# A change to a kernel

A Trainium2 kernel in raw Bass. Each change is traced through the code before it is run; then its result is given, and at the end why.

## The inputs

From the reference program:

~~~python
D_MODEL = 1024
BATCH = 1
SEQ = 512
DEPTH = 1
D_FF = 2816
D_PLE = 256
D_GMLP = D_MODEL
N_SGU_GROUPS = 4
CHUNK = 128
D_POOL = D_MODEL
POOL_WINDOWS = (2, 4, 8, 16)
N_POOL_GROUPS = len(POOL_WINDOWS)
D_IN = 2 * D_GMLP + D_POOL + 2 * D_MODEL
EPS = 1e-6
PLE_DIM = 256
D_MIX = D_MODEL
HEAD_DIM = 64
RMS_EPS = 1e-6
CONV_W = D_MIX // 4
CONV_K = 3
NSA_HEADS = 6
NSA_KV_HEADS = 2
NSA_GROUP = NSA_HEADS // NSA_KV_HEADS
NSA_W = NSA_HEADS * HEAD_DIM
NSA_KV_W = NSA_KV_HEADS * HEAD_DIM
CMP_BLOCK = 32
CMP_STRIDE = 16
SLC_BLOCK = 64
SLC_TOPK = 16
WIN = 512
Q_BLOCK = 128
FORCE_SCORE = 1e4
DIL_PAIRS = ((128, 1), (512, 4), (2048, 16))
DIL_HEADS_PER_PAIR = 2
DIL_HEADS = DIL_HEADS_PER_PAIR * len(DIL_PAIRS)
DIL_W = DIL_HEADS * HEAD_DIM
DIL_BLOCK = 128
IN_SIZES = ((CONV_W,) * 4
            + (NSA_W,) + (NSA_KV_W,) * 6
            + (NSA_HEADS * 3, NSA_W)
            + (DIL_W,) * 4)
D_IN_2 = sum(IN_SIZES)
_drawn_inputs = setup_inputs
def setup_inputs(seed=0):
    out = dict(first_inputs(seed))
    for name, value in second_inputs(seed + 1).items():
        if name != "x":
            out[name + "_2"] = value
    return out
def setup_inputs(seed=0):
    import zlib
    import numpy as np
    out = dict(_drawn_inputs(seed))
    spreads = {}
    factors = {'ffn1_pre_g': 4.346,
     'ffn1_post_g': 6.114,
     'mix_pre_g': 3.965,
     'sgu_norm_g': 23.774,
     'sgu_b': 8.0,
     'pool_scale': 6.094,
     'mix_post_g': 4.649,
     'ffn2_pre_g': 7.28,
     'ffn2_post_g': 8.0,
     'ple_pre_g': 8.0,
     'ple_post_g': 5.193,
     'norm_mix_2': 3.697,
     'conv_b_2': 34.098,
     'cmp_pe_2': 3.257,
     'p_2': 4.297,
     'w_ple_gate_2': 6.116,
     'w_ple_proj_2': 4.275}
    for name, (base, spread) in spreads.items():
        noise = np.random.default_rng([zlib.crc32(name.encode()), seed]).standard_normal(out[name].shape)
        drawn = base * np.exp(spread * noise) if base else spread * noise
        out[name] = __import__('jax').numpy.asarray(drawn.astype(out[name].dtype))
    for name, factor in factors.items():
        out[name] = (out[name] * factor).astype(out[name].dtype)
    return out
~~~

## The kernel

This version passes the check below. Parts that the changes do not touch are left out, as marked.

~~~python
from contextlib import ExitStack
import concourse.bass as bass
from concourse import mybir
F32 = mybir.dt.float32
F32R = mybir.dt.float32r
BF16 = mybir.dt.bfloat16
ALU = mybir.AluOpType
ACT = mybir.ActivationFunctionType
AX = mybir.AxisListType.X
T = 512
D = 1024
FF = 2816
KD = D // 128
NEG = -1.0e30
EPS = 1e-6
NRAW = 3
NSPLIT = 3
AHEAD = 2
# ... lines 19 to 21 left out
class Queue:
    def __init__(self, sem):
        self.sem, self.count, self.items, self.met = sem, 0, [], {}
    def put(self, make, *after, inc=True):
        waits = []
        for tok in flat(after):
            key = tok[0].name
            if self.met.get(key, 0) < tok[1]:
                self.met[key] = tok[1]
                waits.append(tok)
        self.items.append((waits, make, self.sem if inc else None))
# ... lines 33 to 36 left out
    def run(self, eng):
        for waits, make, sem in self.items:
# ... lines 39 to 41 left out
            if sem is not None:
# ... lines 43 to 51 left out
def now(*toks):
    last = {}
    for s, v in flat(toks):
        if s.name not in last or last[s.name][1] < v:
            last[s.name] = (s, v)
    return list(last.values())
class Ring:
    def __init__(self, aps):
        self.aps, self.free, self.at = aps, [[] for _ in aps], 0
    def take(self):
        i = self.at % len(self.aps)
        self.at += 1
        return i, self.aps[i], self.free[i]
class Operand:
    def __init__(self, hi, lo, first=0):
        self.hi, self.lo, self.first = hi, lo, first
# ... lines 68 to 73 stand in the diff
        def sem(name):
            return ctx.enter_context(nc.semaphore(name))
        base, top = 16512, 229344
        place = {"at": base}
        def at(name, shape, dt, offset):
            return nc.alloc_sbuf_tensor_at(name, shape, dt, offset=offset)
# ... lines 80 to 88 left out
        h, _ = sb("h", [128, KD, T], F32)
        xh, _ = sb("xh", [128, KD, T], F32R)
        xl, _ = sb("xl", [128, KD, T], F32R)
# ... lines 92 to 96 left out
        raw, _ = sb("raw", [128, NRAW, 1024], F32)
        whi, _ = sb("whi", [128, NSPLIT, 1024], F32R)
        wlo, _ = sb("wlo", [128, NSPLIT, 1024], F32R)
        act_t, _ = sb("act_t", [128, 4, T], F32)
        tmp_t, _ = sb("tmp_t", [128, 4, T], F32)
        sq_t, _ = sb("sq_t", [128, 2, T], F32)
        rpre, _ = sb("rpre", [128, T], F32)
        rtok, _ = sb("rtok", [128, 4], F32)
        m_o = place["at"]
        place["at"] += 12 * 1024
        vnt, _ = sb("vnt", [128, 4, 256], F32)
        ident, _ = sb("ident", [128, 128], F32)
        identb, _ = sb("identb", [128, 128], BF16)
        ones, _ = sb("ones", [128, 128], F32)
        cols, _ = sb("cols", [128, 104], F32)
        half, _ = sb("half", [128, 16], F32)
        mcaus, _ = sb("mcaus", [128, 128], BF16)
        mband, _ = sb("mband", [128, 2, 128], BF16)
        md4, _ = sb("md4", [128, 2, 128], BF16)
        md16, _ = sb("md16", [128, 2, 128], BF16)
        mcmp, _ = sb("mcmp", [128, 4, 31], F32)
        eps, _ = sb("eps", [128, 1], F32)
        inv, _ = sb("inv", [128, 16], F32)
        gates, _ = sb("gates", [128, 4, 18], F32)
        mv, _ = sb("mv", [128, 4, 2], F32)
        bnst, _ = sb("bnst", [128, 4, 2, 6], F32)
        lnr, _ = sb("lnr", [128, 4], F32)
# ... lines 124 to 127 left out
        emb = at("emb", [128, 4, T], F32, ah_o)
# ... lines 129 to 136 left out
        dq = at("dq", [128, 3, T], F32, bh_o + 14336)
# ... lines 138 to 157 left out
        G = [ctx.enter_context(nc.psum_tensor(f"G{i}", [128, T], F32)) for i in range(4)]
        X = [ctx.enter_context(nc.psum_tensor(f"X{i}", [128, T], F32)) for i in range(4)]
        gfree = [[] for _ in range(4)]
        xfree = [[] for _ in range(4)]
        pe, dve, sca, pool, sp = (Queue(sem(n)) for n in ("s_pe", "s_dve", "s_act", "s_pool", "s_sp"))
# ... lines 163 to 165 left out
        def load(q, dst, src, *after, waits=1):
            n_sem[0] += 1
            s = sem(f"s_ld{n_sem[0]}")
            q.put(lambda e: e.dma_start(dst, src).then_inc(s, 16), *after, inc=False)
            return (s, 16)
        def mm(o, lhs, rhs, start, stop, *after, inc=False):
            return pe.put(lambda e: e.matmul(o, lhs, rhs, start=start, stop=stop), *after, inc=inc)
        def tr(o, i, idn, *after, inc=False):
            return pe.put(lambda e: e.transpose(o, i, idn), *after, inc=inc)
        def act(o, i, fn, *after, **kw):
            return sca.put(lambda e: e.activation(o, i, fn, **kw), *after)
        def copy(q, o, i, *after):
            if q is sca:
                return act(o, i, ACT.Copy, *after)
            return q.put(lambda e: e.tensor_copy(o, i), *after)
        def tt(q, o, i0, i1, op, *after):
            return q.put(lambda e: e.tensor_tensor(o, i0, i1, op), *after)
        def stt(o, i0, s, i1, op0, op1, *after):
            return dve.put(lambda e: e.scalar_tensor_tensor(o, i0, s, i1, op0, op1), *after)
        def ts(q, o, i, s1, s2, op0, op1, *after):
            if s2 is None:
                return q.put(lambda e: e.tensor_scalar(o, i, s1, None, op0), *after)
            return q.put(lambda e: e.tensor_scalar(o, i, s1, s2, op0, op1), *after)
        def red(o, i, op, *after, **kw):
            return dve.put(lambda e: e.tensor_reduce(o, i, AX, op, **kw), *after)
        def rec(o, i, *after):
            return dve.put(lambda e: e.reciprocal(o, i), *after)
        acts = Ring([act_t[:, i, :] for i in range(4)])
        tmps = Ring([tmp_t[:, i, :] for i in range(4)])
        sqs = Ring([sq_t[:, i, :] for i in range(2)])
        units = []
        split_done, pe_done = [], []
# ... lines 198 to 200 left out
        def add_units(pieces_of, nk, wid):
            first = len(units)
# ... lines 203 to 205 left out
        def plain(w, parts, row0=0):
# ... lines 207 to 214 left out
        def send(j):
            pieces, nk, wid = units[j]
            s = j % NRAW
            after = split_done[j - NRAW] if j >= NRAW else []
            v = raw[:, s, 0:nk * wid].rearrange("p (k c) -> p k c", k=nk)
            for p0, p1, k0, n, o, c, src in pieces:
                dst = v[p0:p1, k0:k0 + n, o:o + c] if o is not None else c(v[p0:p1, k0])
                sp.put(lambda e, dst=dst, src=src: e.dma_start(dst, src).then_inc(raw_sem[s], 16), after, inc=False)
                raw_count[s] += 16
            raw_tok.append((raw_sem[s], raw_count[s]))
        def split(j):
            pieces, nk, wid = units[j]
            n = nk * wid
            r, d = j % NRAW, j % NSPLIT
            used = pe_done[j - NSPLIT] if j >= NSPLIT else None
            hi = act(whi[:, d, 0:n], raw[:, r, 0:n], ACT.Copy, raw_tok[j], used)
# ... lines 231 to 241 stand in the diff
                try:
                    next(background[0])
                    return
                except StopIteration:
                    background.pop(0)
# ... lines 247 to 284 stand in the diff
        at_bank = [0]
        def gemm_tile(n):
            b = at_bank[0] % 2
            at_bank[0] += 1
            ahead(n)
            d = n % NSPLIT
            for k in range(KD):
                for wi, xi in ((0, 0), (0, 1), (1, 0)):
                    w, x = (whi, wlo)[wi][:, d, k * 128:(k + 1) * 128], (XO.hi, XO.lo)[xi][:, k, :]
                    s, e = k == 0 and wi + xi == 0, k == KD - 1 and wi == 1
                    t = mm(G[b][:, :], w, x, s, e, split_done[n], XO.ready[k], gfree[b] if s else None, inc=e)
                if k % 2:
                    pump()
            pe_done.append(t)
# ... lines 299 to 301 left out
        def split_tile(i, t, tok, x, k):
            hi = act(x.hi[:, k, :], t, ACT.Copy, tok, x.war[k])
            lo = tt(dve, x.lo[:, k, :], t, x.hi[:, k, :].bitcast(F32), ALU.subtract, hi, x.war[k])
# ... lines 305 to 307 left out
        XO, AO, BO = Operand(xh, xl), Operand(ah, al), Operand(bh, bl)
        PO = Operand(bh, bl, 4)
        A = a
        plan = {}
        def ffn_units(name, wg, wu, wd):
            for hf, (g0, g1) in enumerate(((0, 6), (6, 11))):
# ... lines 314 to 320 left out
                for c in range(2):
                    plan[name, "dn", hf, c] = add_units(plain(wd, [(c * 512, c * 512 + 512)], g0 * 256),
                                                        2 * (g1 - g0), 512)
        def two(name, w, nk, c0=0):
            for c in range(2):
                plan[name, c] = add_units(plain(w, [(c0 + c * 512, c0 + c * 512 + 512)]), nk, 512)
        def inter(names):
            for c in range(2):
                for name, w, nk, c0 in names:
                    plan[name, c] = add_units(plain(w, [(c0 + c * 512, c0 + c * 512 + 512)]), nk, 512)
        ffn_units("ffn1", A["ffn1_w_gate"][0], A["ffn1_w_up"][0], A["ffn1_w_down"][0])
        win = A["w_in"][0]
        two("v", win, KD, D)
        two("u", win, KD, 0)
        two("c", win, KD, 2 * D)
        inter([("ga", win, KD, 3 * D), ("oa", A["w_out_a"][0], KD, 0)])
# ... lines 337 to 343 stand in the diff
        for name, parts in (("dq", [(2578, 2962)]), ("dk", [(2962, 3346)]), ("dv", [(3346, 3730)]),
                            ("vg", [(1792, 1920), (2048, 2194)])):
            plan[name] = add_units(plain(w2, parts), KD, sum(c1 - c0 for c0, c1 in parts))
        def column(*parts):
            o, got = 0, []
            for c0, c1 in parts:
                got.append((0, 128, 0, KD, o, c1 - c0, w2[:, c0:c1].rearrange("(k p) c -> p k c", p=128)))
                o += c1 - c0
            units.append((got, KD, 128))
            return len(units) - 1
# ... lines 354 to 394 left out
        def col(name, m):
            return cols[:, colat[name] + m:colat[name] + m + 1]
# ... lines 397 to 399 left out
        k_ones = pool.put(lambda e: e.memset(ones[:, :], 1.0))
        k_eps = pool.put(lambda e: e.memset(eps[:, :], EPS))
        k_g = tr(X[2][:, 0:8], grow, ident[0:8, 0:8], g_tok, k_id, inc=True)
        k_cols = copy(dve, cols[:, 0:8], X[2][:, 0:8], k_g)
        xfree[2] = [k_cols]
        tmps.free[3] = [k_g]
        def lo(k):
            XO.ready[k] = [stt(XO.lo[:, k, :], h[:, k, :], col("ffn1_pre_g", k), XO.hi[:, k, :].bitcast(F32), ALU.mult,
                               ALU.subtract, XO.ready[k])]
        h_tok = [None] * KD
        for k in range(KD):
            b = (0, 1)[k % 2]
            for i in range(4):
                t = tr(X[b][:, i * 128:(i + 1) * 128], xrow[:, i, k * 128:(k + 1) * 128], ident[:, :],
                       x_tok[k // 2], k_id, xfree[b], inc=(i == 3))
            h_tok[k] = copy(dve, h[:, k, :], X[b][:, :], t)
            xfree[b] = [h_tok[k]]
            XO.ready[k] = [act(XO.hi[:, k, :], h[:, k, :], ACT.Copy, h_tok[k], k_cols, scale=col("ffn1_pre_g", k))]
            if k:
                lo(k - 1)
            if k in (1, 3, 5):
                split(k // 2)
        lo(KD - 1)
        f_tok = [[t] for _ in range(KD)]
        hs = [h[:, m, :] for m in range(KD)]
        fs = [f[:, m, :] for m in range(KD)]
        def sqrt_soon():
# ... lines 427 to 433 stand in the diff
                    self.k_acc = act(self.acc, tile, ACT.Square, tok, fr)
                    return
                i, s, fr = sqs.take()
# ... lines 437 to 541 stand in the diff
                        gfree[p] = [k]
                        k1 = act(s, s, ACT.Silu, k)
                        i, t, fr = tmps.take()
                        k = tt(dve, t, G[2 + p][:, :], rpre[:, :], ALU.mult, done[2 + p], fr)
                        gfree[2 + p] = [k]
                        k = tt(pool, t, t, s, ALU.mult, k1, k)
                        acts.free[si] = [k]
                        split_tile(i, t, k, *hid(2 * (g - g0) + p))
# ... lines 550 to 578 stand in the diff
                for k in range(self.n):
                    (self.p if k < 8 else self.q).war[k % 8] = self.war[k]
        class Pair:
            def __init__(self, p, q):
                self.p, self.q = p, q
            def __getitem__(self, at):
                return self.p[at] if at[1] < 8 else self.q[:, at[1] - 8, :]
        k_idb = k_inv = k_mc = k_mb = k_md = k_cm = k_half = k_wst = sgb_t = pw_t = None
        def prepare():
            nonlocal k_idb, k_inv, k_mc, k_mb, k_md, k_cm, k_half, k_wst, sgb_t, pw_t, k_cols
            ti, rows, fr = tmps.take()
# ... lines 590 to 607 left out
            k_cols = copy(dve, cols[:, :], X[2][:, 0:104], k_g)
            xfree[2] = [k_cols]
            tmps.free[ti] = [k_g]
            k_half = [ts(dve, half[:, 8 * n:8 * n + 8], cols[:, colat[w]:colat[w] + 8], 0.5, None, ALU.mult, None,
# ... lines 612 to 630 left out
            for n, (d, md) in enumerate(((4, md4), (16, md16))):
# ... lines 632 to 637 left out
                kp = mm(X[3][:, n * 128:n * 128 + 128], oh, oh, True, True, ko, inc=True)
                mt = scr[:, 0, 128 + n * 128:256 + n * 128]
                kd = ts(dve, mt, X[3][:, n * 128:n * 128 + 128], -1.0, -NEG, ALU.add, ALU.mult, kp)
                k0 = copy(pool, md[:, 0, :], mt, kd)
                k_md.append(pool.put(lambda e, md=md, mt=mt: e.affine_select(
                    out=md[:, 1, :], in_=mt, pattern=[[-1, 128]], channel_multiplier=1, **keep), kd))
                xfree[3] = [kd]
            for k in range(4):
                BO.war[k] = now(t, k_md, k_cm, kp)
            yield
        background.append(prepare())
        st = ffn("ffn1", first_stats(), 0, "mix_pre_g", pumps=(3,))
# ... lines 650 to 656 stand in the diff
                gfree[i] = [v_tok[i][c]]
                k_bn = dve.put(lambda e, i=i, c=c, v=v: e.bn_stats(bnst[:, i, c, :], v), v_tok[i][c])
        rtok_free[0] = now(rtok_free, v_tok)
        for i in range(4):
            k_ag = dve.put(lambda e, i=i: e.bn_aggr(mv[:, i, :], bnst[:, i, :, :]), k_bn)
        k = act(lnr[:, :], mv[:, :, 1], ACT.Sqrt, k_ag, k_eps, bias=eps[:, 0:1])
        k_lr = rec(lnr[:, :], lnr[:, :], k)
        for i in range(4):
            k_ln[i] = ts(dve, vtok[:, i, :], vtok[:, i, :], mv[:, i, 0:1], lnr[:, i:i + 1], ALU.subtract, ALU.mult,
                         k_lr, v_tok[i])
        def sgu(j, si, u, k_u):
# ... lines 668 to 671 left out
            ti, s, fr = tmps.take()
# ... lines 673 to 682 left out
        for c in range(2):
            done = gemm(plan["u", c], XO, 4, pumps=(1, 3))
            drain_background()
            for m in range(4):
                j = 4 * c + m
                si, u, fr = acts.take()
# ... lines 689 to 691 left out
        def pooled(gi):
# ... lines 693 to 698 left out
            for n in range(2):
                di = 2 * gi + n
                ti, s, fr = tmps.take()
# ... lines 702 to 710 left out
        def windows(c):
            for m in range(4):
# ... lines 713 to 715 left out
                lo, src, k = 0, cpad[:, m, :], [k_c[m], k_csum[0]]
# ... lines 717 to 727 left out
            if c:
                k_cend.append(k4)
            yield
        for c in range(2):
            done = gemm(plan["c", c], XO, 4, pumps=(1, 3))
            drain_background()
            if c == 0:
                k_pad = pool.put(lambda e: e.memset(cpad[:, :, 0:16], 0.0), k_sgu)
                k_c = [k_pad] * 4
            for m in range(4):
                k_c[m] = tt(dve, cpad[:, m, 16:528], G[m][:, :], rpre[:, :], ALU.mult, st.k, done[m], k_c[m], k_sgu)
                gfree[m] = [k_c[m]]
# ... lines 740 to 775 stand in the diff
        def use_a(j, ps, s, toks):
            y_tok[j] = tt(dve, fs[j], ps, s, ALU.mult, toks, k_cend, k_sgu)
            return y_tok[j]
        def use_b(j, ps, s, toks):
            ti, t, fr = tmps.take()
            k0 = tt(dve, t, ps, s, ALU.mult, toks, fr)
            k = tt(pool, t, t, fs[j], ALU.add, k0, y_tok[j])
            f_tok[j] = [k]
            tmps.free[ti] = None
            later.append(lambda: split_tile(ti, t, k, AO, j))
# ... lines 786 to 802 stand in the diff
                    t = tr(X[3][:, i * 128:(i + 1) * 128], prow[:, i, k * 128:(k + 1) * 128], ident[:, :],
                           k_p, xfree[3], inc=(i == 3))
                ti, s, fr = tmps.take()
                kc = copy(dve, s, X[3][:, :], t, fr)
                xfree[3] = [kc]
                PO.war[4 + k] = now(*after)
                split_tile(ti, s, kc, PO, 4 + k)
                yield
# ... lines 811 to 837 stand in the diff
            for m, d in enumerate(dst):
                got.append(stt(d, G[m][:, :], scale[m] if scale else 1.0, rpre[:, :], ALU.mult, ALU.mult, st.k, done[m],
# ... lines 840 to 846 stand in the diff
        k_dv = []
        for i in range(4):
            k_dv.append(act(dv[:, i, :], G[i][:, 0:384], ACT.Copy, done[i], k_b2, st.rt, scale=rtok[:, i:i + 1]))
            gfree[i] = [k_dv[i]]
        ptrs = Ring([ptr[:, i, :] for i in range(3)])
        prbs = Ring([prb[:, i, :] for i in range(4)])
        for r_ in (ptrs, prbs):
            r_.free = [now(f_tok) for _ in r_.aps]
        n_stat = [0]
        k_stat = [pool.put(lambda e: e.memset(stat[:, :], 0.0), f_tok)]
# ... lines 857 to 861 left out
        class Bank:
            def __init__(self, ap, free, i):
                self.ap, self.of, self.i = ap, free, i
# ... lines 865 to 877 left out
        def qk(q, k, k0, i, masks, nm, den, *after):
# ... lines 879 to 882 left out
            for mi, (o, mw, m) in enumerate(masks):
                t = mm(bank.ap[:, o:o + mw], identb[:, :], m, False, mi == len(masks) - 1,
                       k_idb, k_mc, k_mb, k_md, inc=(mi == len(masks) - 1))
# ... lines 886 to 890 left out
        def turn_p(pi, p, nb, k, q):
            bank = turn("t", t_banks)
            for b in range(nb):
                t = tr(bank.ap[:, b * 128:(b + 1) * 128], p[:, b * 128:(b + 1) * 128], ident[:, :], k, bank.free,
                       inc=(b == nb - 1))
            prbs.free[pi] = [t]
            ti, o, fr = ptrs.take()
# ... lines 898 to 1112 left out
        done = gemm(plan["vg"], XO, 4, by_token=True, pumps=(1, 3))
# ... lines 1114 to 1118 left out
        rtok_free[0] = now(rtok_free, k_dv, k_v, k_gt)
# ... lines 1120 to 1127 left out
        for (name, m), n in tiles_in:
# ... lines 1129 to 1139 left out
            elif name == "h":
                u, cv = cac[:, m, :], ccv[:, m, :]
                w = lambda n, m=m: cols[:, colat["conv_w_2"] + 2 * n + m:colat["conv_w_2"] + 2 * n + m + 1]
                si, s, fr = acts.take()
# ... lines 1144 to 1150 left out
            else:
                si, s, fr = acts.take()
                kept[name, m] = (si, s, store_tile(n, s, fr))
                acts.free[si] = [kept[name, m][2]]
            for last_tile, other, first in ((("z", 1), "h", 0), (("dz", 2), None, 5)):
                if (name, m) == last_tile:
# ... lines 1157 to 1159 left out
                    for j, ((si, s, _), k) in enumerate(sil):
                        ti, t, fr = tmps.take()
# ... lines 1162 to 1165 left out
        drain_background()
# ... lines 1167 to 1169 left out
        for c in range(2):
            done = gemm(plan["out2", c], AO, 4, pumps=(3,) if c else (), ks=out2_k)
            for m in range(4):
                j = 4 * c + m
                h_tok[j] = tt(dve, hs[j], G[m][:, :], hs[j], ALU.add, done[m], h_tok[j])
                gfree[m] = [h_tok[j]]
                split_tile(None, hs[j], h_tok[j], XO, j)
        drain_background()
        k_att = now(f_tok, ptrs.free, prbs.free)
        class Final(Sums):
            def __init__(self):
                Sums.__init__(self)
                self.gained = []
            def tile(self, j):
                if j < 4:
                    self.gather(hs[j], h_tok[j])
                else:
                    self.add(hs[j], h_tok[j], j == KD - 1, sqs if j < 6 else acts)
# ... lines 1188 to 1194 stand in the diff
            k0 = tt(dve, t, ps, s, ALU.mult, tk, fr)
            h_tok[j] = tt(dve if j > 5 else pool, hs[j], hs[j], t, ALU.add, k0, h_tok[j], XO.ready[j])
            tmps.free[ti] = [h_tok[j]]
            last.tile(j)
            return k0
        gated("pg2", "pp2", PO, use_p2, None, hooks=({}, last.hooks()), soon=True)
        last.factor()
        orow = out[0].rearrange("(i p) c -> p i c", p=128)
        banks = [(X[1], xfree, 1), (X[2], xfree, 2), (X[3], xfree, 3)] + [(G[i], gfree, i) for i in range(4)]
        for n in range(8):
            hf, i = n // 4, n % 4
# ... lines 1206 to 1215 left out
            sp.put(lambda e, i=i, hf=hf, r=r: e.dma_start(orow[:, i, hf * 512:hf * 512 + 512], r).then_inc(s_out, 16), k,
                   inc=False)
# ... lines 1218 to 1240 left out
def kernel(**inputs):
# ... lines 1242 to 1252 left out
    for i, (shape, dtype) in enumerate(_OUTS):
        dt = _mybir.dt.from_np(_np.dtype(dtype))
        outs.append(nc.dram_tensor(f"out_{i}_dram", shape, dt, kind="ExternalOutput").ap())
# ... lines 1256 to 1258 left out
~~~

## The check

Each version is built for the chip and then run in the instruction-level simulator with its race detector on. The run must end, and the outputs must be finite and agree with the reference within bounds. A version can fail by a data race, a semaphore race, a deadlock, NaN or inf, wrong values, a read of memory that it has not written, or a refusal by the build. The simulator fills memory that was never written with NaN and refuses most reads of bytes that still belong to an earlier tile.

## Change 1, to the kernel above

~~~diff
--- before.py
+++ after.py
@@ -68,6 +68,7 @@
         n = hi.shape[1]
         self.ready = [[] for _ in range(n)]
         self.war = [[] for _ in range(n)]
+        self.part = [[None, None] for _ in range(n)]
 def two_blocks(nc, a, out):
     ctx = ExitStack()
     with ctx:
@@ -231,11 +232,13 @@
             lo = tt(dve, wlo[:, d, 0:n], raw[:, r, 0:n], whi[:, d, 0:n].bitcast(F32), ALU.subtract, hi, raw_tok[j], used)
             split_done.append([hi, lo])
         def ahead(n):
-            while len(split_done) <= min(n + AHEAD, len(units) - 1):
+            while len(split_done) <= min(n + AHEAD, len(units) - 1) and len(split_done) - NSPLIT < len(pe_done):
                 while sent[0] <= min(len(split_done) + NRAW - 1, len(units) - 1):
                     send(sent[0])
                     sent[0] += 1
                 split(len(split_done))
+        def ahead_one():
+            ahead(len(split_done) - AHEAD)
         background = []
         def pump():
             while background:
@@ -247,38 +250,60 @@
         def drain_background():
             while background:
                 pump()
-        def gemm(group, x, tiles, by_token=False, order=None, pumps=(), hooks=None, ks=None):
+        halves = (0, 1)
+        def packed(m, hf):
+            return 2 * hf + m // 2, G[2 * hf + m // 2][:, 256 * (m % 2):256 * (m % 2) + 256]
+        def gemm(group, x, tiles, by_token=False, order=None, pumps=(), hooks=None, ks=None, steps=None, parts=None):
             first, nk, wid = group
             done = [None] * tiles
             order = order or list(range(tiles))
-            for u in range(0, nk, 2):
-                n = first + u // 2
-                ahead(n)
+            steps = steps or [(ui, None) for ui in range((nk + 1) // 2)]
+            for si, (ui, hf) in enumerate(steps):
+                u, n = 2 * ui, first + ui
+                if hf is None:
+                    ahead(n)
+                else:
+                    while len(split_done) <= n:
+                        ahead_one()
                 d = n % NSPLIT
                 kn = min(2, nk - u)
+                ms = [m for m in order if m // 2 == hf] if by_token and hf is not None else order
+                cs = slice(0, T) if by_token or hf is None else slice(256 * hf, 256 * hf + 256)
                 tok = None
-                for ti, m in enumerate(order):
-                    for kk in range(kn):
+                for ti, m in enumerate(ms):
+                    for kk, th in [(kk, th) for th in (halves if parts is not None and hf is None else (hf,))
+                                   for kk in range(kn)]:
                         k = ks[u + kk] if ks else u + kk
                         wv = [w[:, d, kk * wid:(kk + 1) * wid] for w in (whi, wlo)]
                         xv = [v[:, x.first + k, :] for v in (x.hi, x.lo)]
+                        ready = x.ready[x.first + k] if hf is None else x.part[x.first + k][hf]
                         for wi, xi in ((0, 0), (0, 1), (1, 0)):
+                            s, e = u + kk == 0 and wi + xi == 0, u + kk == nk - 1 and wi == 1
+                            b = m
+                            lhs, rhs = None if by_token else wv[wi][:, m * 128:(m + 1) * 128], xv[xi]
                             if by_token:
-                                o, lhs, rhs = G[m][:, 0:wid], xv[xi][:, m * 128:(m + 1) * 128], wv[wi]
+                                o, lhs, rhs = G[m][:, 0:wid], rhs[:, m * 128:(m + 1) * 128], wv[wi]
+                            elif parts is not None:
+                                b, o = packed(m, th)
+                                rhs = rhs[:, 256 * th:256 * th + 256]
+                                begin, stop = s and m % 2 == 0, e and m % 2 == 1
                             else:
-                                lhs = wv[wi][:, m * 128:(m + 1) * 128]
-                                o, rhs = G[m][:, :], xv[xi]
-                            s, e = u + kk == 0 and wi + xi == 0, u + kk == nk - 1 and wi == 1
-                            inc = (kk == kn - 1 and wi == 1) and (u + kk == nk - 1 or ti == tiles - 1)
-                            tok = mm(o, lhs, rhs, s, e, split_done[n], x.ready[x.first + k],
-                                     gfree[m] if s else None, inc=inc)
+                                o, rhs = G[m][:, cs], rhs[:, cs]
+                            if parts is None:
+                                begin, stop = s and (by_token or not hf), e and (by_token or hf is None)
+                            inc = (kk == kn - 1 and wi == 1) and (u + kk == nk - 1 or ti == len(ms) - 1)
+                            tok = mm(o, lhs, rhs, begin, stop, split_done[n], ready, gfree[b] if begin else None,
+                                     inc=inc)
                             if e:
                                 done[m] = tok
+                                if parts is not None:
+                                    parts[m, th] = tok
                     if ti in pumps:
                         pump()
-                    if hooks and (u, ti) in hooks:
-                        hooks[u, ti]()
-                pe_done.append(tok)
+                    if hooks and (si, ti) in hooks:
+                        hooks[si, ti]()
+                if not any(v == ui for v, _ in steps[si + 1:]):
+                    pe_done.append(tok)
             for k in range(nk):
                 x.war[x.first + k] = [pe_done[-1]]
             return done
@@ -337,7 +362,7 @@
         inter([("gb", win, KD, 4 * D), ("ob", A["w_out_b"][0], KD, 0)])
         two("wo", A["w_o"][0], KD)
         ffn_units("ffn2", A["ffn2_w_gate"][0], A["ffn2_w_up"][0], A["ffn2_w_down"][0])
-        for name, c in (("pp", 0), ("pg", 0), ("pg", 1), ("pp", 1)):
+        for name, c in (("pg", 0), ("pp", 0), ("pp", 1), ("pg", 1)):
             w, nk = (A["ple_w_proj"][0], 2) if name == "pp" else (A["ple_w_gate"][0], KD)
             plan[name, c] = add_units(plain(w, [(c * 512, c * 512 + 512)]), nk, 512)
         w2 = A["w_in_2"][0]
@@ -427,7 +452,7 @@
             act(lnr[:, 0:1], eps[:, 0:1], ACT.Sqrt, k_eps)
         class Sums:
             def __init__(self):
-                self.first, self.acc, self.k_acc = True, None, None
+                self.acc, self.k_acc = None, None
             def gather(self, tile, tok):
                 if self.acc is None:
                     self.ai, self.acc, fr = acts.take()
@@ -437,105 +462,159 @@
                 k = act(s, tile, ACT.Square, tok, fr)
                 self.k_acc = tt(pool, self.acc, self.acc, s, ALU.add, k, self.k_acc)
                 sqs.free[i] = [self.k_acc]
-            def gathered(self, last=False):
-                acts.free[self.ai] = [self.total(self.acc, self.k_acc, last)]
+            def gathered(self):
+                acts.free[self.ai] = [self.total(self.acc, self.k_acc, True, False)]
             def add(self, tile, tok, last=False, ring=sqs):
                 i, s, fr = ring.take()
-                ring.free[i] = [self.total(s, act(s, tile, ACT.Square, tok, fr), last)]
-            def total(self, s, k, last):
-                for i in range(4):
-                    self.t = mm(X[0][:, i:i + 1], s[:, i * 128:(i + 1) * 128], ones[:, 0:1], self.first and i == 0,
-                                last and i == 3, k, k_ones, xfree[0] if self.first else None, inc=(i == 3))
-                self.first = False
-                return self.t
-            def factor(self):
-                k = act(rtok[:, :], X[0][:, 0:4], ACT.Sqrt, self.t, k_eps, rtok_free[0], bias=eps[:, 0:1],
+                ring.free[i] = [self.total(s, act(s, tile, ACT.Square, tok, fr), False, last)]
+            def total(self, s, k, first, last, toks=(0, 1, 2, 3), off=0):
+                for i in toks:
+                    t = mm(X[0][:, i:i + 1], s[:, (i - off) * 128:(i - off + 1) * 128], ones[:, 0:1],
+                           first and i == toks[0], last and i == toks[-1], k, k_ones, xfree[0] if first else None,
+                           inc=(i == toks[-1]))
+                self.t = t
+                return t
+            def factor(self, toks=(0, 1, 2, 3)):
+                r = rtok[:, toks[0]:toks[-1] + 1]
+                k = act(r, X[0][:, toks[0]:toks[-1] + 1], ACT.Sqrt, self.t, k_eps, rtok_free[0], bias=eps[:, 0:1],
                         scale=1.0 / D)
                 xfree[0] = [k]
-                self.rt = rec(rtok[:, :], rtok[:, :], k)
-                rtok_free[0] = [self.rt]
-            def diagonal(self):
-                self.si, self.s, fr = sqs.take()
-                self.dg = []
-                for i in range(4):
+                self.rt = rec(r, r, k)
+                rtok_free[0] = now(rtok_free, self.rt)
+            def diagonal(self, toks=(0, 1, 2, 3)):
+                self.si, self.s, fr = tmps.take()
+                self.dg = {}
+                for i in toks:
                     o, r = self.s[:, i * 128:(i + 1) * 128], rtok[:, i:i + 1]
                     if i % 2:
-                        self.dg.append(act(o, ident[:, :], ACT.Copy, self.rt, fr, scale=r))
+                        self.dg[i] = act(o, ident[:, :], ACT.Copy, self.rt, fr, scale=r)
                     else:
-                        self.dg.append(ts(dve, o, ident[:, :], r, None, ALU.mult, None, self.rt, fr))
-                rtok_free[0] = now(self.dg)
-            def spread(self):
-                for i in range(4):
-                    t = mm(X[1][:, i * 128:(i + 1) * 128], ones[:, :], self.s[:, i * 128:(i + 1) * 128], True, True,
-                           self.dg[i], xfree[1], inc=(i == 3))
-                sqs.free[self.si] = [t]
+                        self.dg[i] = ts(dve, o, ident[:, :], r, None, ALU.mult, None, self.rt, fr)
+                rtok_free[0] = now(rtok_free, list(self.dg.values()))
+            def spread(self, toks=(0, 1, 2, 3), b=1):
+                for i in toks:
+                    t = mm(X[b][:, i * 128:(i + 1) * 128], ones[:, :], self.s[:, i * 128:(i + 1) * 128], True, True,
+                           self.dg[i], xfree[b], inc=(i == toks[-1]))
+                tmps.free[self.si] = [t]
                 return t
         rtok_free = [None]
         class Stats(Sums):
             def tile(self, m):
                 self.gather(hs[m], h_tok[m])
-            def hooks(self):
+            def hooks(self, before=None):
                 def last():
-                    self.gathered(True)
+                    acts.free[self.ai] = [self.total(self.acc, self.k_acc, True, True)]
                     self.factor()
                     self.diagonal()
                 def end():
                     t = self.spread()
                     self.k = copy(dve, rpre[:, :], X[1][:, :], t)
                     xfree[1] = [self.k]
-                return {(6, 0): last, (6, 2): end}
-        def operand_hi(m, gain, tok):
-            XO.ready[m] = [act(XO.hi[:, m, :], hs[m], ACT.Copy, tok, k_cols, XO.war[m], scale=gain)]
-        def operand_lo(m, gain):
-            k = stt(XO.lo[:, m, :], hs[m], gain, XO.hi[:, m, :].bitcast(F32), ALU.mult, ALU.subtract, XO.ready[m],
-                    XO.war[m])
-            XO.ready[m] = [k]
+                if before is None:
+                    return {(3, 0): last, (3, 2): end}
+                return {**before.then_hooks(), (6, 0): last, (6, 2): end}
         def first_stats():
             st = Stats()
             for m in range(KD):
                 st.tile(m)
+            st.steps, st.interleave = None, st.hooks()
             return st
+        HALVES = ((0, 1), (2, 3))
         class Post(Sums):
-            def __init__(self):
+            def __init__(self, gain, then):
                 Sums.__init__(self)
-                self.toks = [None] * KD
-                self.between = lambda: None
-            def tile(self, j, tok):
-                self.toks[j] = tok
-                if j < 4:
-                    self.gather(fs[j], tok)
-                else:
-                    self.add(fs[j], tok, j == KD - 1, sqs if j < 6 else acts)
-            def hooks(self):
-                return {(6, 0): self.gathered}
-            def end(self, gain, then):
-                self.factor()
-                self.diagonal()
-                k = self.spread()
-                st = Stats()
-                for m in range(KD):
-                    s = stt(fs[m], fs[m], gain(m), X[1][:, :], ALU.mult, ALU.mult, k, self.toks[m], k_half)
-                    h_tok[m] = tt(dve, hs[m], hs[m], fs[m], ALU.add, s, h_tok[m])
-                    f_tok[m] = [h_tok[m]]
-                    operand_hi(m, col(then, m), h_tok[m])
-                    st.tile(m)
-                    if m == 0:
-                        self.between()
-                    if m:
-                        operand_lo(m - 1, col(then, m - 1))
-                    if m == 4:
-                        ahead(len(split_done) - AHEAD)
-                operand_lo(KD - 1, col(then, KD - 1))
-                xfree[1] = [s]
+                self.gain, self.then = gain, then
+                self.toks, self.parts, self.done = {}, {}, {}
+                self.h, self.hi, self.st = {}, {}, Stats()
+            def early(self, j, tok):
+                self.gather(fs[j], tok)
+                self.toks[j, 0] = self.toks[j, 1] = tok
+            def steps(self, n):
+                return [(u, None) for u in range(n - 2)] + [(u, hf) for hf in range(2) for u in (n - 2, n - 1)]
+            def hooks(self, n, take):
+                def part(m, hf):
+                    tok = take(m, hf, slice(256 * hf, 256 * hf + 256), self.done[m, hf])
+                    self.toks[4 + m, hf] = tok
+                    ring = sqs if m < 2 else acts
+                    i, s, fr = ring.take()
+                    k = act(s[:, 0:256], fs[4 + m][:, 256 * hf:256 * hf + 256], ACT.Square, tok, fr)
+                    ring.free[i] = None
+                    self.parts[m, hf] = (ring, i, s, k)
+                def two_parts(m, hf):
+                    part(m - 1, hf)
+                    part(m, hf)
+                def ready():
+                    self.k_r = [self.spread(HALVES[0]), None]
+                    self.update(0, 0)
+                return {(n - 1, 1): lambda: two_parts(1, 0), (n - 1, 3): lambda: two_parts(3, 0),
+                        (n, 1): lambda: self.sums(0), (n + 1, 0): ready, (n + 1, 1): lambda: two_parts(1, 1),
+                        (n + 1, 3): lambda: two_parts(3, 1)}
+            def sums(self, hf):
+                toks = HALVES[hf]
+                t = self.total(self.acc, self.k_acc, True, False, toks)
+                if hf:
+                    acts.free[self.ai] = [t]
+                for m in range(4):
+                    ring, i, s, k = self.parts[m, hf]
+                    ring.free[i] = [self.total(s, k, False, m == 3, toks, toks[0])]
+                self.factor(toks)
+                self.diagonal(toks)
+            def update(self, m, hf):
+                c = slice(256 * hf, 256 * hf + 256)
+                k = stt(fs[m][:, c], fs[m][:, c], self.gain(m), X[1 + hf][:, c], ALU.mult, ALU.mult, self.k_r[hf],
+                        self.toks[m, hf], k_half)
+                xfree[1 + hf] = [k]
+                k = self.h[m, hf] = tt(dve, hs[m][:, c], hs[m][:, c], fs[m][:, c], ALU.add, k, h_tok[m])
+                self.hi[m, hf] = act(XO.hi[:, m, c], hs[m][:, c], ACT.Copy, k, k_cols, XO.war[m],
+                                     scale=col(self.then, m))
+                if hf:
+                    h_tok[m] = now(self.h[m, 0], k)
+                    f_tok[m] = h_tok[m]
+                    self.st.tile(m)
+            def low(self, m, hf):
+                c = slice(256 * hf, 256 * hf + 256)
+                k = stt(XO.lo[:, m, c], hs[m][:, c], col(self.then, m), XO.hi[:, m, c].bitcast(F32), ALU.mult,
+                        ALU.subtract, self.hi[m, hf], XO.war[m])
+                XO.part[m][hf] = [k]
+                if hf:
+                    XO.ready[m] = now(XO.part[m][0], k)
+            def end(self):
+                for m in range(1, 5):
+                    self.update(m, 0)
+                    self.low(m - 1, 0)
+                    if m == 2:
+                        ahead_one()
+                st = self.st
+                st.steps = [(u, hf) for hf in range(2) for u in range(3)] + [(3, None)]
+                st.interleave = st.hooks(self)
                 return st
-        def ffn(name, st, post_n, then, pumps=(), fill=None):
+            def then_hooks(self):
+                def first():
+                    self.sums(1)
+                    self.update(5, 0)
+                    self.low(4, 0)
+                def second():
+                    self.k_r[1] = self.spread(HALVES[1], 2)
+                    for m in (6, 7):
+                        self.update(m, 0)
+                        self.low(m - 1, 0)
+                    self.low(7, 0)
+                def third():
+                    ahead_one()
+                    for m in range(KD):
+                        self.update(m, 1)
+                        if m:
+                            self.low(m - 1, 1)
+                    self.low(7, 1)
+                return {(0, 1): first, (1, 0): second, (1, 1): third}
+        def ffn(name, st, post_n, then, pumps=()):
             hid = lambda i: (AO, i) if i < 8 else (BO, i - 8)
             toks = [None] * KD
-            post = Post()
+            post = Post(lambda m: half[:, 8 * post_n + m:8 * post_n + m + 1], then)
             for hf, (g0, g1) in enumerate(((0, 6), (6, 11))):
                 for g in range(g0, g1):
-                    done = gemm(plan[name, "gu", g], XO, 4, order=[0, 2, 1, 3], hooks=st.hooks() if g == 0 else None,
-                                pumps=pumps if g else ())
+                    done = gemm(plan[name, "gu", g], XO, 4, order=[0, 2, 1, 3],
+                                **(dict(hooks=st.interleave, steps=st.steps) if g == 0 else dict(pumps=pumps)))
                     for p in range(2):
                         si, s, fr = acts.take()
                         k = tt(dve, s, G[p][:, :], rpre[:, :], ALU.mult, st.k, done[p], fr)
@@ -550,29 +629,31 @@
                 nk = 2 * (g1 - g0)
                 both = Both(AO, BO, nk)
                 for c in range(2):
-                    done = gemm(plan[name, "dn", hf, c], both, 4, hooks=post.hooks() if hf and c else None)
                     if hf and c:
                         sqrt_soon()
-                    def take(m, hf=hf, c=c, done=done):
+                        def take(m, h_, cs, tok):
+                            b, o = packed(m, h_)
+                            gfree[b] = [tt(dve, fs[4 + m][:, cs], o, fs[4 + m][:, cs], ALU.add, tok, toks[4 + m])]
+                            return gfree[b][0]
+                        gemm(plan[name, "dn", hf, c], both, 4, steps=post.steps(g1 - g0), parts=post.done,
+                             hooks=post.hooks(g1 - g0, take))
+                        continue
+                    done = gemm(plan[name, "dn", hf, c], both, 4)
+                    for m in range(4):
                         j = 4 * c + m
                         if hf == 0:
                             toks[j] = act(fs[j], G[m][:, :], ACT.Copy, done[m], f_tok[j])
                         else:
                             toks[j] = tt(dve, fs[j], G[m][:, :], fs[j], ALU.add, done[m], toks[j])
+                            post.early(j, toks[j])
                         gfree[m] = [toks[j]]
-                        if hf:
-                            post.tile(j, toks[j])
-                    if fill and hf and c:
-                        fill(take, post)
-                    else:
-                        for m in range(4):
-                            take(m)
                 both.close()
-            return post.end(lambda m: half[:, 8 * post_n + m:8 * post_n + m + 1], then)
+            return post.end()
         class Both:
             def __init__(self, p, q, n):
                 self.p, self.q, self.n, self.first = p, q, n, 0
                 self.ready = p.ready + q.ready
+                self.part = [[r, r] for r in self.ready]
                 self.war = [None] * 16
                 self.hi, self.lo = Pair(p.hi, q.hi), Pair(p.lo, q.lo)
             def close(self):
@@ -650,7 +731,8 @@
         k_ln = [None] * 4
         v_tok = [[None, None] for _ in range(4)]
         for c in range(2):
-            done = gemm(plan["v", c], XO, 4, by_token=True, hooks=st.hooks() if c == 0 else None)
+            done = gemm(plan["v", c], XO, 4, by_token=True,
+                        **(dict(hooks=st.interleave, steps=st.steps) if c == 0 else {}))
             for i in range(4):
                 v = vtok[:, i, c * 512:(c + 1) * 512]
                 v_tok[i][c] = act(v, G[i][:, :], ACT.Gelu_apprx_tanh, done[i], f_tok, st.rt, scale=rtok[:, i:i + 1])
@@ -740,36 +822,35 @@
             background.append(windows(c))
         pools = [pooled(gi) for gi in range(4)]
         y_tok = [None] * KD
+        def gate_tiles(gname, c, st, **kw):
+            done = gemm(plan[gname, c], XO, 4, pumps=() if kw else (1, 3), **kw)
+            drain_background()
+            sg = []
+            for m in range(4):
+                si, s, fr = acts.take()
+                if st:
+                    k = tt(dve, s, G[m][:, :], rpre[:, :], ALU.mult, st.k, done[m], fr)
+                    gfree[m] = [k]
+                    k = act(s, s, ACT.Sigmoid, k)
+                else:
+                    k = act(s, G[m][:, :], ACT.Sigmoid, done[m], fr)
+                    gfree[m] = [k]
+                sg.append((si, s, k))
+            return sg
         def gated(gname, oname, x, use, st, hooks=({}, {}), soon=False):
             for c in range(2):
-                done = gemm(plan[gname, c], XO, 4, pumps=(1, 3), hooks=hooks[c])
-                drain_background()
-                sg = []
-                for m in range(4):
-                    si, s, fr = acts.take()
-                    if st:
-                        k = tt(dve, s, G[m][:, :], rpre[:, :], ALU.mult, st.k, done[m], fr)
-                        gfree[m] = [k]
-                        k = act(s, s, ACT.Sigmoid, k)
-                    else:
-                        k = act(s, G[m][:, :], ACT.Sigmoid, done[m], fr)
-                        gfree[m] = [k]
-                    sg.append((si, s, k))
+                sg = gate_tiles(gname, c, st, **(dict(hooks=hooks[c]) if hooks[c] else {}))
                 if pools:
                     background.extend(pools[0:2])
                     del pools[0:2]
-                done = None
-                if (oname, c) != ("pp", 0):
-                    done = gemm(plan[oname, c], x, 4, pumps=(3,))
+                done = gemm(plan[oname, c], x, 4, pumps=(3,))
                 drain_background()
                 if soon and c == 1:
                     sqrt_soon()
                 for m in range(4):
                     si, s, k = sg[m]
-                    k = use(4 * c + m, G[m][:, :] if done else None, s, [k, done and done[m]])
-                    if done:
-                        gfree[m] = [k]
-                    acts.free[si] = [k]
+                    gfree[m] = [use(4 * c + m, G[m][:, :], s, [k, done[m]])]
+                    acts.free[si] = gfree[m]
                 while later:
                     later.pop(0)()
         later = []
@@ -786,17 +867,19 @@
             return k0
         gated("ga", "oa", AO, use_a, st)
         gated("gb", "ob", BO, use_b, st)
-        post = Post()
-        for c in range(2):
-            done = gemm(plan["wo", c], AO, 4, hooks=post.hooks() if c else None)
-            if c:
-                sqrt_soon()
-            for m in range(4):
-                j = 4 * c + m
-                k = copy(dve, fs[j], G[m][:, :], done[m], f_tok)
-                gfree[m] = [k]
-                post.tile(j, k)
-        st = post.end(lambda m: col("mix_post_g", m), "ffn2_pre_g")
+        post = Post(lambda m: col("mix_post_g", m), "ffn2_pre_g")
+        done = gemm(plan["wo", 0], AO, 4)
+        for m in range(4):
+            gfree[m] = [copy(dve, fs[m], G[m][:, :], done[m], f_tok)]
+            post.early(m, gfree[m][0])
+        sqrt_soon()
+        def take_o(m, h_, cs, tok):
+            b, o = packed(m, h_)
+            gfree[b] = [copy(dve, fs[4 + m][:, cs], o, tok, f_tok)]
+            return gfree[b][0]
+        AO.part = [[r, r] for r in AO.ready]
+        gemm(plan["wo", 1], AO, 4, steps=post.steps(4), parts=post.done, hooks=post.hooks(4, take_o))
+        st = post.end()
         def embed(k_p, *after):
             for k in range(2):
                 for i in range(4):
@@ -811,27 +894,32 @@
             BO.war[6] = BO.war[7] = [t]
         k_p = load(pool, prow[:, :, :], A["p"][0, 0].rearrange("(i p) c -> p i c", p=128), now(BO.war))
         background.append(embed(k_p, now(BO.war)))
+        st = ffn("ffn2", st, 1, "ple_pre_g", pumps=(3,))
+        post = Post(lambda m: col("ple_post_g", m), "norm_mix_2")
+        sg = gate_tiles("pg", 0, st, hooks=st.interleave, steps=st.steps)
         k_e = [None] * 4
-        def project(take, post):
-            take(0)
-            take(1)
-            done = gemm(plan["pp", 0], PO, 4, hooks={(0, 0): lambda: [take(2), take(3)]})
-            def store_e():
-                for m in range(4):
-                    k_e[m] = act(emb[:, m, :], G[m][:, :], ACT.Copy, done[m])
+        for c in range(2):
+            done = gemm(plan["pp", c], PO, 4)
+            for m in range(4):
+                if c:
+                    k_e[m] = act(emb[:, m, :], G[m][:, :], ACT.Copy, done[m], now(AO.war))
                     gfree[m] = [k_e[m]]
-            post.between = store_e
-        st = ffn("ffn2", st, 1, "ple_pre_g", pumps=(3,), fill=project)
-        post = Post()
-        def use_p(j, ps, s, tk):
-            if ps is None:
-                ps = emb[:, j, :]
-            k = tt(dve, fs[j], ps, s, ALU.mult, tk, f_tok, k_e)
-            post.tile(j, k)
+                else:
+                    si, s, k = sg[m]
+                    gfree[m] = [tt(dve, fs[m], G[m][:, :], s, ALU.mult, k, done[m], f_tok)]
+                    acts.free[si] = gfree[m]
+                    post.early(m, gfree[m][0])
+        def take_p(m, h_, cs, tok):
+            ti, s, fr = tmps.take()
+            b, o = packed(m, h_)
+            gfree[b] = [tt(dve, s[:, cs], o, rpre[:, cs], ALU.mult, tok, st.k, fr)]
+            k = act(s[:, cs], s[:, cs], ACT.Sigmoid, gfree[b])
+            k = tt(dve, fs[4 + m][:, cs], emb[:, m, cs], s[:, cs], ALU.mult, k, k_e[m], f_tok)
+            tmps.free[ti] = [k]
             return k
-        gated("pg", "pp", PO, use_p, st, hooks=(st.hooks(), post.hooks()), soon=True)
-        AO.war = [now(AO.war, post.toks) for _ in range(KD)]
-        st = post.end(lambda m: col("ple_post_g", m), "norm_mix_2")
+        gemm(plan["pg", 1], XO, 4, steps=post.steps(4), parts=post.done, hooks=post.hooks(4, take_p))
+        AO.war = [now(AO.war, list(post.toks.values())) for _ in range(KD)]
+        st = post.end()
         k_b2 = now(PO.war, BO.war, AO.war)
         def store(done, dst, *after, scale=None):
             got = []
@@ -840,7 +928,7 @@
                                *after))
                 gfree[m] = [got[-1]]
             return got
-        k_dq = store(gemm(plan["dq"], XO, 3, hooks=st.hooks()), [dq[:, m, :] for m in range(3)], k_b2,
+        k_dq = store(gemm(plan["dq"], XO, 3, hooks=st.interleave, steps=st.steps), [dq[:, m, :] for m in range(3)], k_b2,
                      scale=[0.125] * 3)
         k_dk = store(gemm(plan["dk"], XO, 3), [dk[:, m, :] for m in range(3)], k_b2)
         done = gemm(plan["dv"], XO, 4, by_token=True)
@@ -1188,7 +1276,7 @@
                 self.gained.append(ts(dve if j == KD - 1 else pool, fs[j], hs[j], col("norm_final_2", j), None, ALU.mult,
                                       None, h_tok[j], k_att))
             def hooks(self):
-                return {(6, 0): self.gathered}
+                return {(3, 0): self.gathered}
         last = Final()
         def use_p2(j, ps, s, tk):
             ti, t, fr = tmps.take()
~~~

### Trace

1. Diff, hunk by hunk.
- `Operand.part`: per-k pair of half tokens.
- `ahead`: extra bound against `len(pe_done)`; new `ahead_one`.
- `gemm`: `steps` of (unit, half), `parts`, and `packed`, which puts tile m, half hf in bank G[2*hf + m//2], columns 256*(m%2) onward.
- Plan: units in the order pg0, pp0, pp1, pg1.
- `Sums`: totals, factor and diagonal over token subsets; the diagonal moves from `sqs` to `tmps`; spread goes to X[1] or X[2].
- `Post`: last gemm in halves, with `update` and `low` spread over hooks.
- `ffn`, `Both`, v, wo, ple, dq: callers of the new form. `Final.hooks` key becomes (3,0).

2. Can `while len(split_done) <= n: ahead_one()` spin? Entering a gemm with first unit F, `len(pe_done)` is F. Splitting F+2 needs F+2-3 = F-1 < F, true. `st.steps` is (0,0),(1,0),(2,0),(0,1),(1,1),(2,1),(3,None). The half steps need F..F+2 only. Unit F+3 is split at step 6, when `pe_done` holds F+3 entries. `Post.steps(4)` is (0,N),(1,N),(2,0),(3,0),(2,1),(3,1); at (1,N) `ahead(F+1)` reaches F+3, and F < F+1 holds. `pe_done` is appended in unit order, since only a unit's last visit appends. The loop ends.

3. Unpacked half steps, gate gemm: `begin = s and (by_token or not hf)`. Step (0,0) starts G[m] over columns 0:256, clearing the bank's bits; step (0,1) writes 256:512 without start and finds clear bits, so it overwrites. Step (3,None) adds to all 512. Values are right. By token, half 0 covers m 0,1 and half 1 covers m 2,3, each with its own bank and start.

4. Packed bits: step 0, m=0, th=0 starts bank 0; m=0, th=1 starts bank 2; m=1 writes bank 0 columns 256:512 without start onto clear bits. Banks 1 and 3 do the same for m=2,3. The start waits for `gfree[b]` of the whole bank. The sums are right.

5. Operands for the half steps: `end` runs `low` 0..3 for half 0, covering (0,0) and (1,0). `first` adds `low(4,0)`, `second` adds 5, 6, 7, before step 2 is issued. `third` gives half 1 before step 3. `XO.ready` is set for 6 and 7 before (3,None). Every token exists when read.

6. `acts` has four slots. The accumulator takes slot a; m=2,3 of half 0 take a+1, a+2; half 1 takes a+3 and then a again, while `acts.free[a]` is not yet set by `sums(1)`. Is the accumulator overwritten? The Square writes `s[:, 0:256]`; `sums(1)` reads accumulator columns 256:512. Columns 0:256 were read by `sums(0)`, issued at (n,1). The Square waits for a DVE token which waits for `done[3,1]`, later on PE. The Trainium skill (TensorE, Part 3) states that MATMULs complete in program order. The slot reuse is ordered, on disjoint columns.

7. `sqs`: both slots go to half 0 and are freed in `sums(0)` at (n,1), before half 1 takes them at (n+1,1). `tmps`: the diagonal slot is taken at (n,1) and freed at (n+1,0) with no take between; `sums(1)` at (0,1) and spread at (1,0) likewise.

8. `update(0,0)` runs inside the pg1 gemm and writes `XO.hi[:, 0, 0:256]`, with `XO.war` from an older gemm. Pg1 reads k=0 only in its step 0. The write follows `k_r[0]`, a spread that PE issues at (5,0), so the reads are over. X[1] and X[2] hold the halves of the spread separately, so half 0's updates never read the bank that half 1's spread writes.

9. `emb` overlays `ah`: its writes wait for `now(AO.war)`, set by `both.close()`, which the `continue` does not skip. `take_p` waits for `k_e[m]`, and pp c=1 tile m is tile 4+m. The data match.

10. Read-out of the packed banks. Hook (n-1,1) runs `two_parts(1, 0)`, that is `part(0,0)` and then `part(1,0)`. `part` passes `self.done[m, hf]`. For m=0 this is the token of tile 0's last matmul, set by `parts[m, th] = tok` with `inc` true because `u + kk == nk - 1`. In `take`, DVE runs `tt(dve, fs[4 + m][:, cs], o, ..., tok, toks[4 + m])`, reading bank 0, columns 0:256, all 128 partitions.

11. What does PE do after that token? In step (n-1,0), ms = 0,1,2,3, so tile 1's six matmuls (two kk, three products) come next, into bank 0 columns 256:512. They are not starts: they wait for `split_done[n]` and the half's operands only. Does issuing the hook after tile 1 order anything? No: `part` puts nothing on PE, and the DVE wait is for tile 0's count. `toks[4]` is far older. Nothing orders the read of bank 0 with tile 1's writes.

12. Could distinct columns excuse it? The Trainium skill (PSUM, bank collisions) says a TensorE write and a VectorE read of one bank and quadrant collide even at disjoint columns, and that guarding must go by bank. `stop` for tile 0 is also false; bank 0's group closes only with tile 1. Tile 2 against tile 3 in bank 1, and half 1 in banks 2 and 3, repeat the pattern, as do `take_o` and `take_p`.

13. First place met: ffn1's last down gemm, hf=1, c=1, n=5, step 4. Here tile 0's token frees a DVE read while six 256-column matmuls into bank 0 are still to run. The half-split X banks avoid this hazard; the packed G banks do not.

14. Weighing: arithmetic, rings and split waits close. The unordered pair is DVE's read of G[0] columns 0:256 against PE's writes to G[0] columns 256:512, a bank conflict whenever DVE is ready. The doubt left is whether the detector goes by bank or by bytes. The forecast is a race on a PSUM bank.

Verdict before the run: it fails with a data race (chance of passing: 30 in 100).

### Result

The version failed with a data race.

~~~text
PsumBankConflict: PSUM bank conflict (core 0): DVE READ(G0) and the earlier PE WRITE(G0) both use PSUM bank 0, partitions 0-31, and nothing orders them: the earlier instruction is PE instruction #1690 and engine DVE is only synchronized with PE instructions through #1686.
Prior Instruction I-8134 :  PE Matmult out=[dt.float32@G0_set+256:[[512, 128], [1, 256]]] in=[dt.float32r@bh_54_set+512:[[4096, 128], [1, 256]], dt.float32r@whi_58_set+2688:[[3072, 128], [1, 128]]] start_tensor_calc=False stop_tensor_calc=False tile_size=(128, 128) tile_position=(0, 0) 
Current Instruction I-2006 : DVE TensorTensor wait:S[s_pe]>=126 out=[dt.float32@f_56_set+2048:[[4096, 128], [1, 256]]] in=[dt.float32@G0_set:[[512, 128], [1, 256]], dt.float32@f_56_set+2048:[[4096, 128], [1, 256]]] op=AluOpType.add  update:S[s_dve]++1
~~~

## Trying a fix

Steps 10 to 13 found it. DVE's read of G0 waits for s_pe>=126, tile 0's token, PE #1686. PE #1690 writes `G0_set+256`; `whi_58_set+2688` is slot 2, kk 1, tile 1. The read must wait for the bank's second tile, `self.done[m | 1, hf]`.

~~~diff
--- before.py
+++ after.py
@@ -534,5 +534,5 @@
             def hooks(self, n, take):
                 def part(m, hf):
-                    tok = take(m, hf, slice(256 * hf, 256 * hf + 256), self.done[m, hf])
+                    tok = take(m, hf, slice(256 * hf, 256 * hf + 256), self.done[m | 1, hf])
                     self.toks[4 + m, hf] = tok
                     ring = sqs if m < 2 else acts
~~~

Each hook calls `two_parts` after the odd tile is issued, so `self.done[m | 1, hf]` exists and is the last write to that packed bank. The one line serves `take`, `take_o` and `take_p`, and every later start waits for `gfree[b]`. No slot or semaphore is added. The risk left is a second fault in parts the run had not reached: the half steps of the next gemm, the reused accumulator slot, or `emb` over `ah`. Chance of passing: 77 in 100.

The patched version passed the check.

The patched version passed the check, so the run confirms the wait on the bank's second tile; it was not run on a chip. The patch cures the fault. It gives up the even tile's read-out beside the odd tile's matmuls; the halves and the packing stay. The forecast's "Each hook calls `two_parts`" is false: four of the six hooks do, and (n,1) and (n+1,0) do not. No further place needs mending.

## Why change 1 failed

The rule that decides the case comes from the Trainium skill's page on PSUM: a TensorE write and a VectorE read of one bank and quadrant collide even at disjoint columns. Before the change each `gemm` tile had its own bank, `G[m]`, and its reader waited for `done[m]`. A chip could be harmed too, where the two accesses overlap in time: the page reports `PSUM_COLLISION` and wrong data for colliding reads (not run here).

The trace in hindsight. Steps 10 to 12 decided it, and they hold. Step 13 named the place the message shows: ffn1's last down gemm has n = 5, so nk = 10; the operand at bh+512 is k = 9, the second k of the unit at step 4, half 0. The doubt in step 14, whether the detector goes by bank or by bytes, is settled: the columns are disjoint and it still objects. The patched version, which differs from the failing one only in that token, also bears out in the simulator what the trace concluded on rings, split waits and half operands.

To carry over. When a change packs two matmul tiles into one PSUM bank, check that each VectorE or ScalarE read is ordered, one way or the other, with every matmul that writes the same quadrants of that bank, not merely with those of its own columns. Here the read waits for the bank's last matmul; a matmul that waits for the read would be ordered too.
